# A change to a kernel

A Trainium2 kernel in Tile. Each change is traced through the code before it is run; then its result is given, and at the end why.

## The inputs

From the reference program:

~~~python
D_MODEL = 1024
BATCH = 1
SEQ = 2048
DEPTH = 1
DEC_BATCH = 8
DEC_SEQ = 4
PAST_LEN = 2048
PAGE_SIZE = 128
ATT_HEAD_DIM = 64
ATT_HEADS = (D_MODEL // 2) // ATT_HEAD_DIM
ATT_KV_HEADS = ATT_HEADS // 4
ATT_GROUP = ATT_HEADS // ATT_KV_HEADS
ATT_WIDTH = ATT_HEADS * ATT_HEAD_DIM
WINDOW = 128
NUM_BUCKETS = 32
MAX_DISTANCE = 128
HG_KEY = 128
HG_VAL = 128
HG_HEADS = (D_MODEL // 2) // HG_VAL
HG_WIDTH = HG_HEADS * HG_VAL
HG_FDIM = HG_HEADS * HG_KEY
HG_CHUNK = 64
MIX_WIDTH = ATT_WIDTH + HG_WIDTH
D_FF = ((8 * D_MODEL // 3 + 127) // 128) * 128
CONV_W = 3
RMS_EPS = 1e-6
SPLITS = (ATT_WIDTH, ATT_KV_HEADS * ATT_HEAD_DIM, ATT_KV_HEADS * ATT_HEAD_DIM,
          HG_FDIM, HG_FDIM, HG_WIDTH, HG_WIDTH)
PROJ_WIDTH = sum(SPLITS)
SPLIT_IDX = [sum(SPLITS[:i + 1]) for i in range(len(SPLITS) - 1)]
kernel_name = 'hymba_swa_sink_hgrn2_convffn_step'
_first_inputs = setup_inputs
_narrow_inputs = setup_inputs
~~~

The reference program's inputs, by name, type and shape:

~~~text
x_prompt: float32 [1, 2048, 1024]
x_sample: float32 [8, 4, 1024]
cache_k_win: float32 [1, 8, 128, 2, 64]
cache_v_win: float32 [1, 8, 128, 2, 64]
state_hgrn: float32 [1, 8, 4, 128, 128]
state_conv: float32 [1, 8, 2, 2816]
norm1_g: float32 [1, 1024]
w_in: float32 [1, 1024, 2816]
attn_sinks: float32 [1, 8]
rel_bias: float32 [32, 8]
lb_gamma: float32 [2, 512]
attn_out_g: float32 [1, 512]
hg_out_g: float32 [1, 512]
w_out: float32 [1, 1024, 1024]
norm2_g: float32 [1, 1024]
w_ffn_in: float32 [1, 1024, 5632]
conv_w: float32 [1, 3, 2816]
conv_b: float32 [1, 2816]
w_ffn_out: float32 [1, 2816, 1024]
final_g: float32 [1024]
~~~

## The kernel

This version passes the check below. Parts that the changes do not touch are left out, as marked.

~~~python
from contextlib import ExitStack
import numpy as np
import concourse.bass as bass
import concourse.tile as tile
from concourse import mybir
from concourse._compat import with_exitstack
F32 = mybir.dt.float32
F32R = mybir.dt.float32r
I32 = mybir.dt.int32
AF = mybir.ActivationFunctionType
ALU = mybir.AluOpType
AX = mybir.AxisListType
P = 128
SEQ = 2048
NS = 32
KT = 8
NH = 4
DFF = 2816
NFF = DFF // P
EPS = 1e-6
# ... lines 21 to 27 stand in the diff
    if _g:
        F_ORDER += [(f"w_fo{_g - 1}", _v, 512) for _v in range(4)]
    F_ORDER += [("w_fi", 4 * _g + 2, 1024), ("w_fi", 4 * _g + 3, 1024)]
F_LAST = [(f"w_fo{NFF // 2 - 1}", _v, 512) for _v in range(4)]
XTRA = 544
TQ = [512, 512, 512, 544]
BLK = [[(0, 512)]] * 3 + [[(0, 272), (272, 272)]]
V_N1, V_N2, V_NF, V_AG, V_HG, V_LB, V_CW, V_CB, V_SK, V_SR = 0, 8, 16, 24, 28, 32, 40, 106, 128, 136
V_N = 137
# ... lines 37 to 40 left out
def hybrid_step(ctx, tc, ins, outs):
# ... lines 42 to 44 left out
    cst = ctx.enter_context(tc.tile_pool(name="cst", bufs=1))
    wp = ctx.enter_context(tc.tile_pool(name="wp", bufs=2))
    xp = ctx.enter_context(tc.tile_pool(name="xp", bufs=1))
    sp = ctx.enter_context(tc.tile_pool(name="sp", bufs=1))
    pg = ctx.enter_context(tc.tile_pool(name="pg", bufs=1, space=bass.MemoryType.PSUM))
    pm = ctx.enter_context(tc.tile_pool(name="pm", bufs=1, space=bass.MemoryType.PSUM))
    dp = ctx.enter_context(tc.tile_pool(name="dp", bufs=1, space=bass.MemoryType.DRAM))
    NX, NA, NB, NL = 48, 8, 7, 4
    NRAW, NPAIR = 2, 3
    def xx(shape, name, dt=F32):
        return xp.tile(shape, dt, tag="xx", name=name, bufs=NX)
    def ta(shape, name, dt=F32):
        return xp.tile(shape, dt, tag="ta", name=name, bufs=NA)
    def tb(shape, name, dt=F32):
        return xp.tile(shape, dt, tag="tb", name=name, bufs=NB)
    def ld(shape, name, dt=F32):
        return xp.tile(shape, dt, tag="ld", name=name, bufs=NL)
# ... lines 62 to 72 stand in the diff
    def hilo(src, hi, lo):
        act(hi, src, AF.Copy)
        dve.tensor_tensor(out=lo, in0=src, in1=hi.bitcast(F32), op=ALU.subtract)
    order = []
    for half in range(2):
        for q in (2 * half, 2 * half + 1):
            order += [("w_in", u, 1024) for u in A_ORDER]
        for q in (2 * half, 2 * half + 1):
            order += [("w_out", u, 1024) for u in range(KT)]
        order += F_ORDER + F_LAST * (1 + half)
    wtiles = {}
# ... lines 84 to 139 stand in the diff
            n += 1
            for x in names:
                step(x)
        if n > 1:
            drained.append((names, n))
    drained = []
    vec = cst.tile([P, V_N], F32, tag="vec", name="vec")
# ... lines 147 to 149 left out
    ident = con[:, C_ID:C_ID + P]
# ... lines 151 to 155 left out
    def rms_rstd(acc, q, dim, name, pcs=None):
        r = tb([P, TQ[q]], f"rs_{name}")
        for o, n in (BLK[q] if pcs is None else pcs):
            ps = mbank([P, n], f"ss_{name}")
            nc.tensor.matmul(ps, lhsT=ones, rhs=acc[:, o:o + n], start=True, stop=True)
            act(r[:, o:o + n], ps, AF.Ln, scale=1.0 / dim, bias=epsc)
# ... lines 162 to 197 stand in the diff
    def load_x(q, k, alloc=ld):
        t = alloc([P, TQ[q]], f"xr{q}_{k}_")
        nc.sync.dma_start(t, ins[f"x{q}"][:, k, :])
        return t
    def norm1_sum(q):
# ... lines 203 to 213 stand in the diff
    lanes["n"].append(norm1(0))
    drain("n")
    xraw.clear()
    lmask = cst.tile([P, 64 * 7 + P], I32, tag="lmask", name="lmask")
    nc.sync.dma_start(lmask, ins["lmask"])
    one_b = xx([32, 392], "one_b")
    nc.sync.dma_start(one_b, ins["one_b"])
    msk_b = xx([8, 384], "msk_b")
    nc.sync.dma_start(msk_b, ins["msk_b"])
# ... lines 223 to 245 stand in the diff
        for z in range(2):
            nc.sync.dma_start(sel[z], ins["sel"][:, 4 * z:4 * z + 4, :])
        sps = mbank([P, 132], "sps")
        for h in range(8):
            nc.tensor.matmul(sps, lhsT=sel[h // 4][:, h % 4, :], rhs=bias[h // 2][0:4, h % 2, 0:132],
# ... lines 251 to 280 left out
    dve.tensor_scalar(out=lbt[:, 2, :], in0=lm, scalar1=1.0, scalar2=None, op0=ALU.subtract)
    ctail = cst.tile([P, NFF, 2], F32, tag="ctail", name="ctail")
    nc.gpsimd.memset(ctail, 0.0)
    cst_s = cst.tile([P, NFF, 8, 2], F32, tag="cst_s", name="cst_s")
    nc.sync.dma_start(cst_s, ins["conv_s"])
    kprev = [None]
# ... lines 287 to 299 stand in the diff
        st = {}
        st["k"] = kh, kl = xx([P, T], f"kh{q}", F32R), xx([P, T], f"kl{q}", F32R)
        vt = st["vt"] = xx([P, T], f"vt{q}")
        st["kraw"] = sp.tile([P, P + NS], F32, tag="kraw", name="kraw", bufs=1) if q == 3 else None
        for u in range(6):
            if u == 2:
                drain("a")
                qo = st["qo"] = xp.tile([P, 4, T], F32, tag="qo", name=f"qo{q}", bufs=1)
            w = take("w_in", u, P)
            for o, n, ps in prod(q, "w_in", u, w, xn[q], "ga"):
                if u == 0:
                    hi, lo = kh[:, o:o + n], kl[:, o:o + n]
# ... lines 312 to 323 left out
    def attention(q, st):
        (kh, kl), vt, qo = st["k"], st["vt"], st["qo"]
        kj = kprev[0]
        vp = []
        def pad_v(j):
# ... lines 329 to 335 stand in the diff
            vp.append(v)
        if kj is not None:
            for t, s in zip(kj, (kh, kl)):
# ... lines 339 to 348 left out
        def scores(j, kv):
            has = not (q == 0 and j == 0)
            nk = 256 if has else P
            if j == 0:
                kc = kj if has else (kh[:, 0:P], kl[:, 0:P])
            else:
                kc = (kh[:, (j - 1) * P:(j + 1) * P], kl[:, (j - 1) * P:(j + 1) * P])
            vb = [vlast if j == 0 else vp[j - 1], vp[j]] if has else [vp[j]]
# ... lines 357 to 362 stand in the diff
                for c2 in range(2):
                    c = 2 * hp + c2
                    for i, (a, b) in enumerate(((qh, kc[0]), (qh, kc[1]), (ql, kc[0]))):
                        nc.tensor.matmul(sps_[:, c2, :], lhsT=a[r, c, :], rhs=b[r, :],
# ... lines 367 to 435 stand in the diff
                dve.tensor_copy(t[:, 0:P], s[:, 384:512].bitcast(F32))
# ... lines 437 to 443 stand in the diff
            attention_sample(qo, st["kraw"], vt, bias_s)
            yield
# ... lines 446 to 451 stand in the diff
        for c in range(4):
            t = xx([P, TQ[q]], f"mix{q}_{c}")
# ... lines 454 to 459 stand in the diff
        nc.sync.dma_start(outs["nks"], kraw[:, P:P + NS])
        nc.sync.dma_start(outs["nvs"], vt[:, 512:544])
        qbd = xx([P, 8, 4, 2, 4], "qbd")
        dve.memset(qbd, 0.0)
        for kv in range(2):
# ... lines 465 to 477 left out
        vs = xx([NS, P], "vs")
        act(vs, vps, AF.Copy)
        ops = obank([P, 8, 4, 2, 4], "opss")
        for z in range(2):
            sps_ = sbank([P, 160], "spss")
            for b in range(4):
                lq = qbd[:, 4 * z + b].rearrange("p t v c -> p (t v c)")
                nc.tensor.matmul(sps_[32 * b:32 * b + 32, 0:P], lhsT=lq, rhs=ck[z][:, b, :], start=True, stop=True)
# ... lines 486 to 499 stand in the diff
            dve.tensor_tensor(out=den, in0=den, in1=es, op=ALU.add)
            dve.reciprocal(den, den)
            dve.tensor_scalar(out=p_, in0=p_, scalar1=den, scalar2=None, op0=ALU.mult)
            t1 = mbank([P, P], "t1")
            nc.tensor.transpose(t1, p_[:, 0:P], ident)
# ... lines 505 to 514 left out
        for kv in range(2):
# ... lines 516 to 518 left out
    def val_proj(q):
        xh, xl = xn[q]
        vh = [xx([P, 512], f"vh{q}{j}") for j in range(4)]
        if q == 3:
            vh.append(xx([NS, 512], "vhs"))
        for g in range(2):
            ws = [take("w_in", 6 + 2 * g + kh, 256, kh == 0) for kh in range(2)]
            for j, v in enumerate(vh):
# ... lines 527 to 529 left out
                gemm(ps, [(xh[k][:, c], xl[k][:, c], ws[k // 4][0][:, k % 4, :], ws[k // 4][1][:, k % 4, :])
                          for k in range(KT)])
                act(v[:, 256 * g:256 * g + 256], ps, AF.Copy)
                if j == len(vh) - 1:
# ... lines 534 to 566 stand in the diff
        T = TQ[q]
# ... lines 568 to 574 stand in the diff
        dve.tensor_tensor(out=qf, in0=qf, in1=qs[:, 1:T:2], op=ALU.mult)
        kk = sg
        dve.tensor_scalar(out=kk, in0=sg, scalar1=nml, scalar2=oml, op0=ALU.mult, op1=ALU.add)
        qfs = None
        if q == 3:
# ... lines 580 to 586 stand in the diff
            e = ta([P, 512], "lev")
            ev, cv_, qv, kv_ = bview(e, b), bview(cb, b), bview(qs, b), bview(kk, b)
            n = 512 // (2 * b)
            dve.tensor_tensor(out=ev, in0=cv_, in1=cv_[:, :, 0:1, b - 1:b].to_broadcast([P, n, 2, b]), op=ALU.subtract)
            act(ev[:, :, 1, :], ev[:, :, 1, :], AF.Exp)
            act(ev[:, :, 0, :], ev[:, :, 0, :], AF.Exp, scale=-1.0)
            lev[b] = e
        def level2(b):
            ev, qv, kv_ = bview(lev[b], b), bview(qs, b), bview(kk, b)
            dve.tensor_tensor(out=ev[:, :, 1, :], in0=ev[:, :, 1, :], in1=qv[:, :, 1, :], op=ALU.mult)
            dve.tensor_tensor(out=ev[:, :, 0, :], in0=ev[:, :, 0, :], in1=kv_[:, :, 0, :], op=ALU.mult)
        def pairs(b):
            ps = mbank([P, 4, 64], "lps")
            for c in range(4):
                if b == 1:
                    l, r = kk[:, c * P:(c + 1) * P], qf[:, c * 64:c * 64 + 64]
                else:
                    l = lev[b][:, c * P:(c + 1) * P]
                    r = bview(l, b, P)[:, :, 1, :]
                nc.tensor.matmul(ps[:, c, :], lhsT=l, rhs=r, start=True, stop=True)
            li = LEVELS.index(b) if b > 1 else 6
            m = lmask[:, 64 * li:64 * li + 64].rearrange("p (n b) -> p n b", b=b)
            dve.copy_predicated(out=A.rearrange("p c (n two b) -> p c n two b", two=2, b=b)[:, :, :, 1, :],
                                mask=m.unsqueeze(1).to_broadcast([P, 4, 64 // b, b]),
# ... lines 611 to 638 stand in the diff
            cs8 = cb[:, 512:544].rearrange("p (b t) -> p b t", t=4)
            dve.tensor_tensor(out=ke[:, 512:544].rearrange("p (b t) -> p b t", t=4),
                              in0=cs8[:, :, 3:4].to_broadcast([P, 8, 4]), in1=cs8, op=ALU.subtract)
        act(ke, ke, AF.Exp)
        ebl = small([P, 12], "ebl")
        act(ebl[:, 0:4], cb4[:, :, P - 1], AF.Exp)
        if q == 3:
# ... lines 646 to 668 stand in the diff
        for c in range(4):
            nc.tensor.matmul(ups[:, c, :], lhsT=kt[:, c, :], rhs=vh[c][:, hv], start=True, stop=True)
        ss = [state[h]]
        sm = ta([P, 3, P], "smid")
# ... lines 673 to 682 left out
        ops = obank([P, 4, P], "oph")
        for c in range(4):
            nc.tensor.matmul(ops[:, c, :], lhsT=vh[c][:, hv], rhs=A[:, c, :], start=True, stop=ss[c] is None)
            if ss[c] is not None:
                nc.tensor.matmul(ops[:, c, :], lhsT=ss[c], rhs=qe[:, c * P:(c + 1) * P], start=False, stop=True)
        osq = tb([P, T], "osq")
        act(osq[:, :512], ops.rearrange("p c t -> p (c t)"), AF.Square)
# ... lines 690 to 708 stand in the diff
        act(ev[:, :, 1, :], ev[:, :, 1, :], AF.Exp)
        act(ev[:, :, 0, :], ev[:, :, 0, :], AF.Exp, scale=-1.0)
        dve.tensor_tensor(out=ev[:, :, 1, :], in0=ev[:, :, 1, :], in1=bview(qs[:, w], 2, NS)[:, :, 1, :], op=ALU.mult)
        dve.tensor_tensor(out=ev[:, :, 0, :], in0=ev[:, :, 0, :], in1=bview(kk[:, w], 2, NS)[:, :, 0, :], op=ALU.mult)
        ps = mbank([NS, 64], "lpss")
        nc.tensor.matmul(ps[:, 0:16], lhsT=e, rhs=ev[:, :, 1, :], start=True, stop=True)
        nc.tensor.matmul(ps[:, 16:32], lhsT=kk[:, w], rhs=qfs, start=True, stop=True)
        nc.tensor.matmul(ps[:, 32:64], lhsT=kk[:, w], rhs=qs[:, w], start=True, stop=True)
        A = small([NS, NS], "amats", 1)
        dve.memset(A, 0.0)
        dve.copy_predicated(out=bview(A, 2, NS)[:, :, 1, :], mask=lmask[0:NS, 320:336].rearrange("p (n b) -> p n b", b=2),
# ... lines 720 to 729 stand in the diff
        for z in range(2):
            nc.sync.dma_start(s0[z], ins["st"][:, h, 4 * z:4 * z + 4, :])
            for b in range(4):
                bb = 4 * z + b
                nc.tensor.matmul(ops_s[:, 4 * bb:4 * bb + 4], lhsT=s0[z][:, b, :],
                                 rhs=qe[:, 512 + 4 * bb:516 + 4 * bb], start=False, stop=(bb == 7))
        for z in range(2):
            vm = ta([NS, 4, P], "vm")
            dve.tensor_tensor(out=vm, in0=vs[:, hv].unsqueeze(1).to_broadcast([NS, 4, P]),
                              in1=bm[:, 4 * z:4 * z + 4].unsqueeze(2).to_broadcast([NS, 4, P]), op=ALU.mult)
            ups = mbank([P, 4, P], "upss")
            nc.tensor.matmul(ups.rearrange("p b v -> p (b v)"), lhsT=kt, rhs=vm.rearrange("p b v -> p (b v)"),
                             start=True, stop=True)
            for b in range(4):
                dve.scalar_tensor_tensor(out=s0[z][:, b, :], in0=s0[z][:, b, :], scalar=ebl[:, 4 + 4 * z + b:5 + 4 * z + b],
                                         in1=ups[:, b, :], op0=ALU.mult, op1=ALU.add)
            nc.sync.dma_start(outs["nss"][:, h, 4 * z:4 * z + 4, :], s0[z])
        return ops_s
    bm = cst.tile([NS, 8], F32, tag="bm", name="bm")
# ... lines 749 to 784 stand in the diff
    def norm2(q):
        x2[q] = ([], [])
        return norm_hilo(q, "n2", x1[q].__getitem__, KT, V_N2, 1024, x2[q])
    def ffn_in(qs, gi, gj, j):
        wa = take("w_fi", 2 * j, P)
# ... lines 790 to 793 left out
        yt = xp.tile([P, 4, TQ[qs[1]]], F32R, tag="qo", name=f"yq{j}", bufs=1) if gj == 1 else None
        for qi, q in enumerate(qs):
            if len(x2[q][0]) < KT:
                drain("n")
            T = TQ[q]
# ... lines 799 to 820 left out
            if gj == 0:
                hi, lo = ta([P, T], "fyh", F32R), ta([P, T], "fyl", F32R)
            else:
                hi, lo = yt[:, 2 * qi, :T], yt[:, 2 * qi + 1, :T]
# ... lines 825 to 832 left out
    fi = [0]
    def ffn_out(qs, gi, ys, sums=False):
        G = len(ys)
        for v in range(4):
            wh, wl = take(f"w_fo{gi}", v, 256)
            for qi, q in enumerate(qs):
                for u2 in range(2):
# ... lines 840 to 846 stand in the diff
                        dve.tensor_tensor(out=t, in0=t, in1=ps, op=ALU.add)
                    if sums:
                        accs["nf", q] = add_square(accs.get(("nf", q)), x1[q][2 * v + u2], "nf")
            done()
# ... lines 851 to 857 stand in the diff
                                     op0=ALU.mult, op1=ALU.mult)
            nc.sync.dma_start(outs[f"y{q}"][:, k, :], x[k])
# ... lines 860 to 867 stand in the diff
        qa, qb = 2 * half, 2 * half + 1
# ... lines 869 to 881 stand in the diff
        pend = None
        last = NFF // 2 - 1
        for gi in range(last + 1):
            ys = [ffn_in(qs, gi, 0, 2 * gi)]
            if pend is not None:
# ... lines 887 to 890 left out
            pend = (gi, ys)
        if half == 0:
            drain("n")
            lanes["n"].append(norm1(2))
            ffn_out(qs, *pend, sums=True)
            drain("n")
# ... lines 897 to 901 left out
    drain("n")
    nc.sync.dma_start(outs["ncp"], ctail)
    nc.sync.dma_start(outs["ncs"], cst_s)
    if drained:
        print("drained", drained)
def _buckets(n):
    n = np.maximum(n, 0)
    nf = np.maximum(n, 1).astype(np.float32)
# ... lines 910 to 940 left out
    return con, lm, onehot.astype(np.float32), msk, sel, bm, np.ascontiguousarray(np.eye(P, dtype=np.float32)[::-1])
# ... lines 942 to 944 left out
def _layout(i):
# ... lines 946 to 951 left out
    qa = [np.concatenate([w[:, 64 * c:64 * c + 64], w[:, 256 + 64 * c:320 + 64 * c]], 1) for c in range(4)]
# ... lines 953 to 957 left out
    for h in range(4):
        units.append(_tile_k(fh[:, P * h:P * h + P]))
        units.append(_tile_k(qh[:, P * h:P * h + P]))
    for h in range(4):
        units.append(_tile_k(gh[:, P * h:P * h + P]))
# ... lines 963 to 969 stand in the diff
    for j in range(NFF):
        units.append(_tile_k(wf[:, P * j:P * j + P]))
        units.append(_tile_k(wf[:, DFF + P * j:DFF + P * j + P]))
# ... lines 973 to 980 left out
    sink = i["attn_sinks"][0]
# ... lines 982 to 1004 left out
def _unlayout(o):
    y = np.concatenate([o[f"y{q}"] for q in range(4)], 2).transpose(2, 1, 0).reshape(SEQ + NS, 1024)
    def kv(t):
# ... lines 1008 to 1031 left out
    return tuple(np.ascontiguousarray(t, dtype=np.float32) for t in res)
~~~

## The check

Each version is built for the chip and then run in the instruction-level simulator with its race detector on. The run must end, and the outputs must be finite and agree with the reference within bounds. A version can fail by a data race, a semaphore race, a deadlock, NaN or inf, wrong values, a read of memory that it has not written, or a refusal by the build. The simulator fills memory that was never written with NaN and refuses most reads of bytes that still belong to an earlier tile. Tile gives a tile its slot at its first write; tiles of one tag take their slots in the order in which the code first writes them, while other ready work may be reordered; a deadlock over slots is found when the kernel is built. The race detector takes semaphore waits and drains, with what follows from them, as order. Queue order serves between TensorE's matmuls and transposes, except in the row-tile case below; on another engine it does not order a compute instruction's write after an earlier compute instruction's read, whatever the distance. It also counts as data races, when nothing orders them, two engines on one PSUM bank and 32-partition quadrant, reads included; two matmuls from different row tiles of one tiling mode into one bank and quadrant; and two Pool instructions in which different Q7 cores both read or both write the same 16 partitions, the cores being counted from each operand's start partition. A wait on an engine's compute instruction covers its earlier compute instructions. Most reads of SBUF or PSUM bytes last written under another tensor's name are refused, padding included.

## Change 1, to the kernel above

~~~diff
--- before.py
+++ after.py
@@ -21,7 +21,8 @@
 NEG = -1.0e30
 LEVELS = (64, 32, 16, 8, 4, 2)
 GROUPS = (2,) * 11
-A_ORDER = (6, 7, 8, 9, 10, 11, 0, 1, 2, 3, 4, 5, 12, 13, 18, 19, 14, 15, 20, 21, 16, 17)
+A_ORDER = (6, 7, 8, 9, 10, 11, 12, 13, 0, 1, 2, 3, 4, 5, 14, 15, 16, 17, 18, 19, 20, 21)
+MIX_ORDER = (4, 5, 0, 1, 2, 3, 6, 7)
 F_ORDER = []
 for _g in range(NFF // 2):
     F_ORDER += [("w_fi", 4 * _g, 1024), ("w_fi", 4 * _g + 1, 1024)]
@@ -62,11 +63,11 @@
     def gbank(shape, name):
         return pg.tile(shape, F32, tag="g", name=name, bufs=2)
     def sbank(shape, name):
-        return pm.tile(shape, F32, tag="s", name=name, bufs=2)
+        return mbank(shape, name)
     def obank(shape, name):
         return pm.tile(shape, F32, tag="o", name=name, bufs=2)
     def mbank(shape, name):
-        return pm.tile(shape, F32, tag="m", name=name, bufs=2)
+        return pm.tile(shape, F32, tag="m", name=name, bufs=4)
     ctx.enter_context(tc.manual_schedule(engines=ENG))
     def small(shape, name, bufs=4):
         return sp.tile(shape, F32, tag="s_" + name, name=name, bufs=bufs)
@@ -84,56 +85,75 @@
     raws = {}
     wnext = {"load": 0, "split": 0, "take": 0, "done": 0}
     def load_weights(upto):
-        while wnext["load"] < min(upto, wnext["split"] + NRAW, len(order)):
+        while wnext["load"] < min(upto, wnext["split"] - len(halves) + NRAW, len(order)):
             i = wnext["load"]
             name, u, n = order[i]
             raws[i] = wp.tile([P, 1024], F32, tag="raw", name=f"wr{i}", bufs=NRAW)
             nc.sync.dma_start(raws[i][:, :n], ins[name][u])
             wnext["load"] += 1
+    def split_lo():
+        while halves:
+            raw, hi, lo = halves.pop(0)
+            dve.tensor_tensor(out=lo, in0=raw, in1=hi.bitcast(F32), op=ALU.subtract)
     def prefetch(upto):
         load_weights(len(order))
         while wnext["split"] < min(upto, wnext["done"] + NPAIR, len(order)):
             i = wnext["split"]
             n = order[i][2]
+            if i not in raws:
+                split_lo()
+                load_weights(len(order))
             hi = wp.tile([P, 1024], F32R, tag="hl", name=f"wh{i}", bufs=2 * NPAIR)
             lo = wp.tile([P, 1024], F32R, tag="hl", name=f"wl{i}", bufs=2 * NPAIR)
-            hilo(raws.pop(i)[:, :n], hi[:, :n], lo[:, :n])
+            raw = raws.pop(i)
+            act(hi[:, :n], raw[:, :n], AF.Copy)
+            halves.append((raw[:, :n], hi[:, :n], lo[:, :n]))
             wtiles[i] = (hi, lo)
             wnext["split"] += 1
-            load_weights(len(order))
+        load_weights(len(order))
+    halves = []
     def take(name, u, width, first=True):
         i = wnext["take"]
         assert order[i][:2] == (name, u), (order[i], name, u)
         if first:
             wnext["done"] = i
         prefetch(i + 1)
+        if i == wnext["split"] - 1:
+            split_lo()
         wnext["take"] += 1
         n = order[i][2]
         return tuple(t[:, :n].rearrange("p (k f) -> p k f", f=width) for t in wtiles.pop(i))
     def done():
         wnext["done"] = wnext["take"]
-    def gemm(out, terms):
+    def gemm(out, terms, pause=None):
         n = 3 * len(terms)
         i = 0
         for wh, wl, xh, xl in terms:
             for a, b in ((wh, xh), (wh, xl), (wl, xh)):
                 nc.tensor.matmul(out, lhsT=a, rhs=b, start=(i == 0), stop=(i == n - 1))
                 i += 1
+                if pause is not None and 2 * i == n:
+                    pause()
     lanes = {"a": [], "h": [], "n": []}
     width = {"a": 1, "h": 2, "n": 1}
     def step(lane):
         for g in lanes[lane][:width[lane]]:
             if next(g, "end") == "end":
                 lanes[lane].remove(g)
-    rate = {"a": 1.0, "h": 1.0, "n": 2.0}
+    rate = {"a": 1.0, "h": 1.0, "n": 1.0}
     credit = {"a": 0.0, "h": 0.0, "n": 0.0}
-    def tick():
-        prefetch(wnext["take"] + 2)
-        for lane in ("a", "h", "n"):
+    def advance(*names):
+        for lane in names:
             credit[lane] += rate[lane]
             while credit[lane] >= 1.0:
                 credit[lane] -= 1.0
                 step(lane)
+    def pause():
+        split_lo()
+        advance("a", "n")
+    def tick():
+        prefetch(wnext["take"] + 2)
+        advance("h", "n")
     def drain(*names):
         n = 0
         while any(lanes[x] for x in names):
@@ -162,36 +182,48 @@
             act(r[:, o:o + n], r[:, o:o + n], AF.Exp, scale=-0.5)
         return r
     def add_square(acc, x, name):
+        t = (xx if acc is None and name not in ("an", "n1 ") else tb)([P, x.shape[1]], f"sq_{name.strip()}")
+        act(t, x, AF.Square)
         if acc is None:
-            acc = (tb if name == "an" else xx)([P, x.shape[1]], f"acc_{name}")
-            act(acc, x, AF.Square)
-        else:
-            t = tb([P, x.shape[1]], f"sq_{name}")
-            act(t, x, AF.Square)
-            dve.tensor_tensor(out=acc, in0=acc, in1=t, op=ALU.add)
+            return [t]
+        sum_squares(acc)
+        acc.append(t)
         return acc
+    def sum_squares(acc):
+        if len(acc) > 1:
+            t = acc.pop()
+            dve.tensor_tensor(out=acc[0], in0=acc[0], in1=t, op=ALU.add)
+        return acc[0]
     accs = {}
-    def squares(q, key, get, n, per=2):
+    def squares(q, key, get, n, per=2, name=None):
         acc = None
         for k in range(n):
-            acc = add_square(acc, get(k), key)
+            acc = add_square(acc, get(k), name or key)
             if k % per == per - 1 and k < n - 1:
                 yield
-        accs[key, q] = acc
-        yield
-    def norm_hilo(q, key, get, n, goff, dim, dst, per=2):
-        r = rms_rstd(accs.pop((key, q)), q, dim, f"{key}{q}")
-        yield
-        for k in range(n):
-            h = tb([P, TQ[q]], f"h_{key}{q}")
-            dve.scalar_tensor_tensor(out=h, in0=get(k), scalar=vec[:, goff + k:goff + k + 1], in1=r,
-                                     op0=ALU.mult, op1=ALU.mult)
-            hi = xx([P, TQ[q]], f"hi_{key}{q}_{k}_", F32R)
-            lo = xx([P, TQ[q]], f"lo_{key}{q}_{k}_", F32R)
-            hilo(h, hi, lo)
-            dst[0].append(hi)
-            dst[1].append(lo)
-            if k % per == per - 1:
+            accs[key, q] = acc
+        sum_squares(acc)
+        yield
+    def norm_hilo(q, key, get, n, goff, dim, dst, per=2, inplace=False):
+        r = rms_rstd(sum_squares(accs.pop((key, q))), q, dim, f"{key}{q}")
+        yield
+        pend = None
+        for k in range(n + 1):
+            if k < n:
+                x = get(k)
+                h = x if inplace else tb([P, TQ[q]], f"h_{key}{q}")
+                dve.scalar_tensor_tensor(out=h, in0=x, scalar=vec[:, goff + k:goff + k + 1], in1=r,
+                                         op0=ALU.mult, op1=ALU.mult)
+                hi = xx([P, TQ[q]], f"hi_{key}{q}_{k}_", F32R)
+                act(hi, h, AF.Copy)
+            if pend is not None:
+                h0, hi0 = pend
+                lo = xx([P, TQ[q]], f"lo_{key}{q}_{k - 1}_", F32R)
+                dve.tensor_tensor(out=lo, in0=h0, in1=hi0.bitcast(F32), op=ALU.subtract)
+                dst[0].append(hi0)
+                dst[1].append(lo)
+            pend = (h, hi)
+            if k % per == per - 1 and k < n - 1:
                 yield
     xn = {}
     xraw = {}
@@ -203,11 +235,11 @@
         if q == 0:
             xraw[0] = [load_x(q, k, xx) for k in range(KT)]
             return squares(q, "n1", xraw[0].__getitem__, KT)
-        return squares(q, "n1", lambda k: load_x(q, k), KT)
+        return squares(q, "n1", lambda k: load_x(q, k), KT, name="n1 " if q == 2 else "n1")
     def norm1(q):
         xn[q] = ([], [])
         get = xraw[q].__getitem__ if q == 0 else lambda k: load_x(q, k)
-        return norm_hilo(q, "n1", get, KT, V_N1, 1024, xn[q])
+        return norm_hilo(q, "n1", get, KT, V_N1, 1024, xn[q], inplace=True)
     lanes["n"].append(norm1_sum(0))
     prefetch(2)
     drain("n")
@@ -223,23 +255,30 @@
     anti = xx([P, P], "anti")
     nc.sync.dma_start(anti, ins["anti"])
     scr = dp.tile([8, 384], F32, tag="scr", name="scr")
-    rps = mbank([8, 384], "rps")
-    nc.tensor.matmul(rps, lhsT=one_b[:, 384:392], rhs=one_b[:, :384], start=True, stop=True)
-    rsb = xx([8, 384], "rsb")
-    dve.tensor_tensor(out=rsb, in0=rps, in1=msk_b, op=ALU.add)
-    nc.sync.dma_start(scr, rsb)
     bias = []
-    for h2 in range(4):
-        hk = xx([P, 2, 256], "hk")
-        s0 = scr[0:1, 0:256]
-        nc.sync.dma_start(hk, bass.AP(tensor=s0.tensor, offset=s0.offset + 2 * h2 * 384,
-                                      ap=[[1, P], [384, 2], [1, 256]]))
-        bps = mbank([P, 2, 256], "bps")
-        nc.tensor.matmul(bps.rearrange("p a b -> p (a b)"), lhsT=anti, rhs=hk.rearrange("p a b -> p (a b)"),
-                         start=True, stop=True)
-        bt = cst.tile([P, 2, 256], F32, tag=f"bias{h2}", name=f"bias{h2}")
-        dve.tensor_copy(bt, bps)
-        bias.append(bt)
+    def build_bias():
+        rps = mbank([8, 384], "rps")
+        nc.tensor.matmul(rps, lhsT=one_b[:, 384:392], rhs=one_b[:, :384], start=True, stop=True)
+        rsb = xx([8, 384], "rsb")
+        dve.tensor_tensor(out=rsb, in0=rps, in1=msk_b, op=ALU.add)
+        nc.sync.dma_start(scr, rsb)
+        hks = []
+        for h2 in range(4):
+            hk = xx([P, 2, 256], "hk")
+            s0 = scr[0:1, 0:256]
+            nc.sync.dma_start(hk, bass.AP(tensor=s0.tensor, offset=s0.offset + 2 * h2 * 384,
+                                          ap=[[1, P], [384, 2], [1, 256]]))
+            hks.append(hk)
+        yield
+        yield
+        for h2 in range(4):
+            bps = mbank([P, 2, 256], "bps")
+            nc.tensor.matmul(bps.rearrange("p a b -> p (a b)"), lhsT=anti, rhs=hks[h2].rearrange("p a b -> p (a b)"),
+                             start=True, stop=True)
+            bt = cst.tile([P, 2, 256], F32, tag=f"bias{h2}", name=f"bias{h2}")
+            dve.tensor_copy(bt, bps)
+            bias.append(bt)
+            yield
     def bias_sample():
         bias_s = xx([P, 2, 160], "bias_s")
         sel = [ld([4, 4, P], "sel") for _ in range(2)]
@@ -287,13 +326,15 @@
     vprev = [None]
     state = [None] * NH
     mixt = {}
+    ready = set()
     vhs = {}
     gates = {}
-    def prod(q, name, u, w, src, pname):
+    def prod(q, name, u, w, src, pname, hook=pause):
         xh, xl = src
         for o, n in BLK[q]:
             ps = gbank([P, n], pname)
-            gemm(ps, [(w[0][:, k, :], w[1][:, k, :], xh[k][:, o:o + n], xl[k][:, o:o + n]) for k in range(KT)])
+            gemm(ps, [(w[0][:, k, :], w[1][:, k, :], xh[k][:, o:o + n], xl[k][:, o:o + n]) for k in range(KT)],
+                 hook if o == 0 else None)
             yield o, n, ps
     def att_proj(q):
         T = TQ[q]
@@ -329,7 +370,7 @@
             vtp = mbank([P, P], "vtp")
             nc.tensor.transpose(vtp, vt[:, j * P:(j + 1) * P], ident)
             v = xx([P, 8, 64], "vpad", F32R)
-            dve.memset(v.bitcast(F32), 0.0)
+            nc.gpsimd.memset(v.bitcast(F32), 0.0)
             src = vtp.rearrange("p (a d) -> p a d", a=2)
             act(v[:, 0:4:3, :], src, AF.Copy)
             dve.tensor_tensor(out=v[:, 4:8:3, :], in0=src, in1=v[:, 0:4:3, :].bitcast(F32), op=ALU.subtract)
@@ -357,6 +398,10 @@
             qh, ql = qhl[j]
             r = slice(64 * kv, 64 * kv + 64)
             mx = small([P, 4], "mx")
+            ngm = small([P, 4], "ngm")
+            den = small([P, 4], "den")
+            es = small([P, 4], "es")
+            sink = vec[:, V_SK + 4 * kv:V_SK + 4 * kv + 4]
             pt = []
             for hp in range(2):
                 sps_ = sbank([P, 2, nk], "sps")
@@ -367,69 +412,72 @@
                                          start=(i == 0), stop=(i == 2))
                 p_ = ta([P, 2, nk], "pp")
                 h0 = 4 * kv + 2 * hp
-                dve.tensor_tensor(out=p_, in0=sps_, in1=bias[h0 // 2][:, :, 256 - nk:256], op=ALU.add)
-                dve.tensor_reduce(out=mx[:, 2 * hp:2 * hp + 2], in_=p_, axis=AX.X, op=ALU.max)
+                for c2 in range(2):
+                    c = 2 * hp + c2
+                    dve.tensor_tensor_reduce(out=p_[:, c2, :], in0=sps_[:, c2, :],
+                                             in1=bias[h0 // 2][:, c2, 256 - nk:256], scale=1.0,
+                                             scalar=sink[:, c:c + 1], op0=ALU.add, op1=ALU.max,
+                                             accum_out=mx[:, c:c + 1])
                 pt.append(p_)
-            sink = vec[:, V_SK + 4 * kv:V_SK + 4 * kv + 4]
-            ngm = small([P, 4], "ngm")
-            dve.tensor_tensor(out=mx, in0=mx, in1=sink, op=ALU.max)
             dve.tensor_scalar(out=ngm, in0=mx, scalar1=-1.0, scalar2=None, op0=ALU.mult)
-            den = small([P, 4], "den")
-            es = small([P, 4], "es")
             dve.tensor_tensor(out=es, in0=sink, in1=mx, op=ALU.subtract)
             act(es, es, AF.Exp)
             for c in range(4):
                 act(pt[c // 2][:, c % 2, :], pt[c // 2][:, c % 2, :], AF.Exp, bias=ngm[:, c:c + 1],
                     accum_out=den[:, c:c + 1])
+            return j, kv, pt, vb, nk, den, es
+        def scale(u):
+            j, kv, pt, vb, nk, den, es = u
             dve.tensor_tensor(out=den, in0=den, in1=es, op=ALU.add)
             dve.reciprocal(den, den)
             for c in range(4):
                 dve.tensor_scalar(out=pt[c // 2][:, c % 2, :], in0=pt[c // 2][:, c % 2, :],
                                   scalar1=den[:, c:c + 1], scalar2=None, op0=ALU.mult)
             return j, kv, pt, vb, nk
-        def flip(u):
+        opsd = {}
+        def flip(u, kb):
             j, kv, pt, vb, nk = u
-            ts = []
-            for kb in range(nk // P):
-                tp = mbank([P, 4, P], "tp")
-                for c in range(4):
-                    nc.tensor.transpose(tp[:, c, :], pt[c // 2][:, c % 2, kb * P:(kb + 1) * P], ident)
-                th = tb([P, 4, P], "th", F32R)
-                tl = tb([P, 4, P], "tl", F32R)
-                act(th, tp, AF.Copy)
-                dve.tensor_tensor(out=tl, in0=tp, in1=th.bitcast(F32), op=ALU.subtract)
-                ts.append((th, tl))
-            return u + (ts,)
-        opsd = {}
-        def values(u):
-            j, kv, pt, vb, nk, ts = u
-            if kv == 0:
+            tp = mbank([P, 4, P], "tp")
+            for c in range(4):
+                nc.tensor.transpose(tp[:, c, :], pt[c // 2][:, c % 2, kb * P:(kb + 1) * P], ident)
+            th = tb([P, 4, P], "th", F32R)
+            tl = tb([P, 4, P], "tl", F32R)
+            act(th, tp, AF.Copy)
+            dve.tensor_tensor(out=tl, in0=tp, in1=th.bitcast(F32), op=ALU.subtract)
+            return u, kb, th, tl
+        def values(f):
+            (j, kv, pt, vb, nk), kb, th, tl = f
+            last = nk // P - 1
+            if kv == 0 and kb == 0:
                 opsd[j] = obank([P, 4, P], "ops")
             ops = opsd[j].rearrange("p a d -> p (a d)")
-            for kb, (th, tl) in enumerate(ts):
-                vf = vb[kb].rearrange("p a d -> p (a d)")
-                vh, vl = vf[:, P * kv:P * kv + P], vf[:, 256 + P * kv:256 + P * kv + P]
-                for i, (a, b) in enumerate(((vh, th), (vh, tl), (vl, th))):
-                    nc.tensor.matmul(ops, lhsT=a, rhs=b.rearrange("p a d -> p (a d)"),
-                                     start=(kv == 0 and kb == 0 and i == 0),
-                                     stop=(kv == 1 and kb == len(ts) - 1 and i == 2))
-            if kv == 1:
-                act(qo[:, :, j * P:(j + 1) * P], opsd[j], AF.Copy)
+            vf = vb[kb].rearrange("p a d -> p (a d)")
+            vh, vl = vf[:, P * kv:P * kv + P], vf[:, 256 + P * kv:256 + P * kv + P]
+            for i, (a, b) in enumerate(((vh, th), (vh, tl), (vl, th))):
+                nc.tensor.matmul(ops, lhsT=a, rhs=b.rearrange("p a d -> p (a d)"),
+                                 start=(kv == 0 and kb == 0 and i == 0), stop=(kv == 1 and kb == last and i == 2))
+            if kv == 1 and kb == last:
+                act(qo[:, :, j * P:(j + 1) * P], opsd.pop(j), AF.Copy)
         prev = None
+        pend = None
         for j in range(4):
             for kv in range(2):
+                if pend is not None:
+                    values(pend)
                 if prev is not None:
-                    prev = flip(prev)
+                    pend = flip(prev, 0)
                 cur = scores(j, kv)
                 yield
-                if prev is not None:
-                    values(prev)
+                if pend is not None:
+                    values(pend)
+                    pend = flip(prev, 1) if prev[4] > P else None
+                prev = scale(cur)
                 if kv == 1 and j < 3:
                     split_q(j + 1)
                     pad_v(j + 1)
-                prev = cur
                 yield
-        prev = flip(prev)
+        values(pend)
+        pend = flip(prev, 0)
         if q < 3:
             kprev[0] = tuple(sp.tile([P, 256], F32R, tag="kj", name=f"kj{q}", bufs=2) for _ in range(2))
             for t, s in zip(kprev[0], (kh, kl)):
@@ -437,7 +485,10 @@
             vprev[0] = sp.tile([P, 8, 64], F32R, tag="vlast", name="vlast", bufs=1)
             dve.tensor_copy(vprev[0], vp[3].bitcast(F32))
         yield
-        values(prev)
+        values(pend)
+        pend = flip(prev, 1)
+        yield
+        values(pend)
         yield
         if q == 3:
             bias_s = bias_sample()
@@ -446,6 +497,7 @@
         acc = None
         for c in range(4):
             acc = add_square(acc, qo[:, c, :], "an")
+        acc = sum_squares(acc)
         yield
         r = rms_rstd(acc, q, 512, f"an{q}")
         yield
@@ -454,6 +506,7 @@
             dve.scalar_tensor_tensor(out=t, in0=qo[:, c, :], scalar=vec[:, V_AG + c:V_AG + c + 1], in1=r,
                                      op0=ALU.mult, op1=ALU.mult)
             mixt[q, c] = t
+            ready.add((q, c))
     def attention_sample(qo, kraw, vt, bias_s):
         nc.sync.dma_start(outs["nkp"], kraw[:, 0:P])
         nc.sync.dma_start(outs["nvp"], vt[:, 384:512])
@@ -486,14 +539,14 @@
                 nc.tensor.matmul(sps_[32 * b:32 * b + 32, P:160], lhsT=lq, rhs=kraw[:, P:P + NS], start=True, stop=True)
             p_ = xx([P, 160], "pps")
             dve.tensor_tensor(out=p_, in0=sps_, in1=bias_s[:, z, :], op=ALU.add)
-            mx = small([P, 1], "mxs")
+            mx = small([P, 1], "mxs", 2)
             sink = vec[:, V_SR:V_SR + 1]
             dve.tensor_reduce(out=mx, in_=p_, axis=AX.X, op=ALU.max)
             dve.tensor_tensor(out=mx, in0=mx, in1=sink, op=ALU.max)
-            ngm = small([P, 1], "ngms")
+            ngm = small([P, 1], "ngms", 2)
             dve.tensor_scalar(out=ngm, in0=mx, scalar1=-1.0, scalar2=None, op0=ALU.mult)
-            es = small([P, 1], "ess")
-            den = small([P, 1], "dens")
+            es = small([P, 1], "ess", 2)
+            den = small([P, 1], "dens", 2)
             dve.tensor_tensor(out=es, in0=sink, in1=mx, op=ALU.subtract)
             act(es, es, AF.Exp)
             act(p_, p_, AF.Exp, bias=ngm, accum_out=den)
@@ -534,33 +587,48 @@
                     done()
                 if j % 2 == 1:
                     tick()
+                else:
+                    pause()
         vhs[q] = vh
     def bview(t, b, w=512):
         return t[:, :w].rearrange("p (n two b) -> p n two b", two=2, b=b)
-    def fq_proj(q, h):
+    def head_proj(q, h):
         T = TQ[q]
         sg = xx([P, T], "sg")
         qs = xx([P, T], "qs")
         w = take("w_in", 10 + 2 * h, P)
         for o, n, ps in prod(q, "w_in", 0, w, xn[q], "gf"):
-            act(sg[:, o:o + n], ps, AF.Sigmoid)
+            act(sg[:, o:o + n], ps, AF.Copy)
         done()
         tick()
         w = take("w_in", 11 + 2 * h, P)
         for o, n, ps in prod(q, "w_in", 0, w, xn[q], "gq"):
             act(qs[:, o:o + n], ps, AF.Sigmoid)
+            if o == 0:
+                act(sg, sg, AF.Sigmoid)
             dve.tensor_tensor(out=qs[:, o:o + n], in0=ps, in1=qs[:, o:o + n], op=ALU.mult)
         lanes["h"].append(hgrn(q, h, sg, qs))
         done()
         tick()
+    def gated(q, h, get):
+        if (q, 4 + h) in mixt:
+            t = mixt[q, 4 + h]
+            g = tb([P, TQ[q]], f"gt{q}")
+            get(g)
+            dve.tensor_tensor(out=t, in0=t, in1=g, op=ALU.mult)
+            ready.add((q, 4 + h))
+        else:
+            t = mixt[q, 4 + h] = xx([P, TQ[q]], f"mix{q}_{4 + h}")
+            get(t)
     def gate_proj(q, h):
         w = take("w_in", 18 + h, P)
-        t = xx([P, TQ[q]], f"mix{q}_{4 + h}")
-        for o, n, ps in prod(q, "w_in", 0, w, xn[q], "gg"):
-            act(t[:, o:o + n], ps, AF.Sigmoid)
-            dve.scalar_tensor_tensor(out=t[:, o:o + n], in0=ps, scalar=vec[:, V_HG + h:V_HG + h + 1],
-                                     in1=t[:, o:o + n], op0=ALU.mult, op1=ALU.mult)
-        mixt[q, 4 + h] = t
+        def get(g):
+            for o, n, ps in prod(q, "w_in", 0, w, xn[q], "gg"):
+                act(g[:, o:o + n], ps, AF.Sigmoid)
+                dve.scalar_tensor_tensor(out=g[:, o:o + n], in0=ps, scalar=vec[:, V_HG + h:V_HG + h + 1],
+                                         in1=g[:, o:o + n], op0=ALU.mult, op1=ALU.mult)
+        gated(q, h, get)
+        nc.scalar.preload_act_table_set("natural_log_exp_and_others")
         done()
         tick()
     def hgrn(q, h, sg, qs):
@@ -568,7 +636,9 @@
         vh = vhs[q]
         lbc, oml, nml = lbt[:, 0, h:h + 1], lbt[:, 1, h:h + 1], lbt[:, 2, h:h + 1]
         cb = xx([P, T], "cb")
+        nc.scalar.preload_act_table_set("natural_log_exp_and_others")
         act(cb, sg, AF.Ln, scale=oml, bias=lbc)
+        yield
         dve.tensor_tensor_scan(out=cb, data0=reset[:, :T], data1=cb, initial=0.0, op0=ALU.mult, op1=ALU.add)
         qf = tb([P, T // 2], "qf")
         dve.tensor_scalar(out=qf, in0=sg[:, 1:T:2], scalar1=oml, scalar2=lbc, op0=ALU.mult, op1=ALU.add)
@@ -580,7 +650,7 @@
             qfs = small([P, 16], "qfs", 2)
             dve.tensor_copy(qfs, qf[:, 256:272])
         A = xx([P, 4, P], "amat")
-        dve.memset(A, 0.0)
+        nc.gpsimd.memset(A, 0.0)
         yield
         lev = {}
         def level(b):
@@ -611,28 +681,17 @@
                                 data=ps.rearrange("p c (n b) -> p c n b", b=b))
         pairs(1)
         level(64)
-        level(32)
-        level2(64)
-        level2(32)
-        yield
-        pairs(64)
-        pairs(32)
-        level(16)
-        level(8)
-        level2(16)
-        level2(8)
-        yield
-        pairs(16)
-        pairs(8)
-        level(4)
-        level(2)
-        level2(4)
+        yield
+        for b in LEVELS[1:]:
+            if b < 32:
+                pairs(4 * b)
+            level2(2 * b)
+            level(b)
+            yield
+        pairs(4)
         level2(2)
-        yield
-        pairs(4)
-        pairs(2)
         cb4 = cb[:, :512].rearrange("p (c t) -> p c t", t=P)
-        ke = xx([P, T], "ke")
+        ke = ta([P, T], "ke")
         dve.tensor_tensor(out=ke[:, :512].rearrange("p (c t) -> p c t", t=P), in0=cb4[:, :, P - 1:P].to_broadcast([P, 4, P]),
                           in1=cb4, op=ALU.subtract)
         if q == 3:
@@ -646,23 +705,31 @@
             act(ebl[:, 4:12], cs8[:, :, 3], AF.Exp)
         lvs = None
         if q == 3:
-            lvs = small([P, NS], "levs", 1)
+            lvs = small([P, NS], "levs", 2)
             ev, cv_ = bview(lvs, 2, NS), bview(cb[:, 512:544], 2, NS)
             dve.tensor_tensor(out=ev, in0=cv_, in1=cv_[:, :, 0:1, 1:2].to_broadcast([P, 8, 2, 2]), op=ALU.subtract)
         qe = cb
         act(qe, cb, AF.Exp)
+        yield
+        pairs(2)
         dve.tensor_tensor(out=ke, in0=ke, in1=kk, op=ALU.mult)
         dve.tensor_tensor(out=qe, in0=qe, in1=qs, op=ALU.mult)
-        yield
         ps = mbank([P, 4, P], "lps0")
         for c in range(4):
             nc.tensor.matmul(ps[:, c, :], lhsT=kk[:, c * P:(c + 1) * P], rhs=qs[:, c * P:(c + 1) * P], start=True, stop=True)
         dve.copy_predicated(out=A, mask=lmask[:, 448:448 + P].unsqueeze(1).to_broadcast([P, 4, P]), data=ps)
+        yield
         ktp = mbank([P, 4, P], "ktp")
         for c in range(4):
             nc.tensor.transpose(ktp[:, c, :], ke[:, c * P:(c + 1) * P], ident)
         kt = tb([P, 4, P], "kt")
         act(kt, ktp, AF.Copy)
+        kts = None
+        if q == 3:
+            ktp = mbank([NS, P], "ktps")
+            nc.tensor.transpose(ktp, ke[:, 512:544], ident)
+            kts = ta([NS, P], "kts")
+            act(kts, ktp, AF.Copy)
         yield
         ups = mbank([P, 4, P], "ups")
         hv = slice(h * P, (h + 1) * P)
@@ -690,19 +757,18 @@
         pcs = [(0, 512)]
         if q == 3:
             nc.sync.dma_start(outs["nsp"][:, h, :], state[h])
-            ops_s = hgrn_sample(h, kk, qs, qfs, lvs, ke, qe, ebl, vh[4])
+            ops_s = hgrn_sample(h, kk, qs, qfs, lvs, kts, qe, ebl, vh[4])
             act(osq[:, 512:544], ops_s, AF.Square)
             pcs.append((512, NS))
         yield
         r = rms_rstd(osq, q, 128, f"hn{q}{h}", pcs)
-        dve.tensor_tensor(out=r[:, :512], in0=ops.rearrange("p c t -> p (c t)"), in1=r[:, :512], op=ALU.mult)
-        if q == 3:
-            dve.tensor_tensor(out=r[:, 512:544], in0=ops_s, in1=r[:, 512:544], op=ALU.mult)
-        while (q, 4 + h) not in mixt:
-            yield
-        t = mixt[q, 4 + h]
-        dve.tensor_tensor(out=t, in0=t, in1=r, op=ALU.mult)
-    def hgrn_sample(h, kk, qs, qfs, e, ke, qe, ebl, vs):
+        yield
+        def get(t):
+            dve.tensor_tensor(out=t[:, :512], in0=ops.rearrange("p c t -> p (c t)"), in1=r[:, :512], op=ALU.mult)
+            if q == 3:
+                dve.tensor_tensor(out=t[:, 512:544], in0=ops_s, in1=r[:, 512:544], op=ALU.mult)
+        gated(q, h, get)
+    def hgrn_sample(h, kk, qs, qfs, e, kt, qe, ebl, vs):
         w = slice(512, 544)
         hv = slice(h * P, (h + 1) * P)
         ev = bview(e, 2, NS)
@@ -720,10 +786,6 @@
                             data=ps[:, 0:16].rearrange("p (n b) -> p n b", b=2))
         dve.copy_predicated(out=A[:, 1:NS:2], mask=lmask[0:NS, 384:400], data=ps[:, 16:32])
         dve.copy_predicated(out=A, mask=lmask[0:NS, 448:480], data=ps[:, 32:64])
-        ktp = mbank([NS, P], "ktps")
-        nc.tensor.transpose(ktp, ke[:, w], ident)
-        kt = ta([NS, P], "kts")
-        act(kt, ktp, AF.Copy)
         s0 = [ld([P, 4, P], "s0") for _ in range(2)]
         ops_s = sbank([P, NS], "ophs")
         nc.tensor.matmul(ops_s, lhsT=vs[:, hv], rhs=A, start=True, stop=False)
@@ -749,36 +811,49 @@
     nc.sync.dma_start(bm, ins["bm"])
     def mixer(q, ahead=None):
         val_proj(q)
-        fq_proj(q, 0)
+        if q == 0:
+            lanes["n"].append(build_bias())
+        head_proj(q, 0)
+        head_proj(q, 1)
         att_proj(q)
-        fq_proj(q, 1)
-        gate_proj(q, 0)
-        gate_proj(q, 1)
         if ahead is not None:
             lanes["n"].append(norm1_sum(ahead))
-        fq_proj(q, 2)
-        gate_proj(q, 2)
-        gate_proj(q, 3)
-        fq_proj(q, 3)
+        head_proj(q, 2)
+        head_proj(q, 3)
+        for h in range(NH):
+            gate_proj(q, h)
     x1 = {}
+    mhl = {}
+    def split_mix(q):
+        mh, ml = mhl[q] = ([], [])
+        pend = None
+        for k in MIX_ORDER + (None,):
+            if k is not None:
+                t = mixt.pop((q, k))
+                mh.append(xx([P, TQ[q]], f"mh{q}{k}", F32R))
+                act(mh[-1], t, AF.Copy)
+            if pend is not None:
+                t0, h0 = pend
+                ml.append(xx([P, TQ[q]], f"ml{q}", F32R))
+                dve.tensor_tensor(out=ml[-1], in0=t0, in1=h0.bitcast(F32), op=ALU.subtract)
+            pend = (t, mh[-1])
+            if len(ml) % 2 == 1:
+                yield
     def mixer_out(q):
         t = []
-        mh, ml = [], []
-        for k in range(KT):
-            mh.append(xx([P, TQ[q]], f"mh{q}{k}", F32R))
-            ml.append(xx([P, TQ[q]], f"ml{q}{k}", F32R))
-            hilo(mixt.pop((q, k)), mh[k], ml[k])
         acc = None
         for u in range(KT):
             xr = ld([P, TQ[q]], f"xo{q}_{u}")
             nc.sync.dma_start(xr, ins[f"x{q}"][:, u, :])
             t.append(xx([P, TQ[q]], f"x1_{q}{u}"))
             w = take("w_out", u, P)
-            for o, n, ps in prod(q, "w_out", u, w, (mh, ml), "go"):
+            for o, n, ps in prod(q, "w_out", u, w, mhl[q], "go"):
                 dve.tensor_tensor(out=t[u][:, o:o + n], in0=xr[:, o:o + n], in1=ps, op=ALU.add)
             acc = add_square(acc, t[u], "n2")
             done()
             tick()
+        sum_squares(acc)
+        del mhl[q]
         x1[q] = t
         accs["n2", q] = acc
     x2 = {}
@@ -840,7 +915,7 @@
                     f = slice(u2 * P, u2 * P + P)
                     for o, n in BLK[q]:
                         fi[0] += 1
-                        ps = (sbank, obank, mbank)[fi[0] % 3]([P, n], "fpo")
+                        ps = (mbank, mbank, obank)[fi[0] % 3]([P, n], "fpo")
                         gemm(ps, [(wh[:, j, f], wl[:, j, f], ys[j][qi][0][:, o:o + n], ys[j][qi][1][:, o:o + n])
                                   for j in range(G)])
                         t = x1[q][2 * v + u2][:, o:o + n]
@@ -851,7 +926,7 @@
             tick()
     def final(q):
         x = x1[q]
-        r = rms_rstd(accs.pop(("nf", q)), q, 1024, f"fin{q}")
+        r = rms_rstd(sum_squares(accs.pop(("nf", q))), q, 1024, f"fin{q}")
         yield
         for k in range(KT):
             dve.scalar_tensor_tensor(out=x[k], in0=x[k], scalar=vec[:, V_NF + k:V_NF + k + 1], in1=r,
@@ -860,8 +935,14 @@
             if k % 2 == 1:
                 yield
     def apart(*gens):
+        gens = list(gens)
         while gens:
             gens = [g for g in gens if next(g, "end") != "end"]
+            step("a")
+            step("h")
+    def until(q):
+        while any((q, k) not in ready for k in range(KT)):
+            drained.append("mix")
             step("a")
             step("h")
     for half in range(2):
@@ -869,13 +950,13 @@
         mixer(qa, qb)
         apart(norm1(qb))
         mixer(qb)
-        while any((qa, k) not in mixt for k in range(KT)):
-            drained.append("mix")
-            step("a")
-            step("h")
+        until(qa)
+        apart(split_mix(qa))
         mixer_out(qa)
         lanes["n"].append(norm2(qa))
-        drain("a", "h", "n")
+        until(qb)
+        drain("n")
+        apart(split_mix(qb))
         mixer_out(qb)
         lanes["n"].append(norm2(qb))
         qs = (qa, qb)
@@ -963,7 +1044,8 @@
     a["w_in"] = np.stack(units)
     wo = i["w_out"][0]
     rows = [np.concatenate([wo[64 * c:64 * c + 64], wo[256 + 64 * c:320 + 64 * c]], 0) for c in range(4)]
-    wo = np.concatenate(rows + [wo[512:]], 0)
+    rows += [wo[512 + P * h:640 + P * h] for h in range(4)]
+    wo = np.concatenate([rows[k] for k in MIX_ORDER], 0)
     a["w_out"] = np.stack([_tile_k(wo[:, P * u:P * u + P]) for u in range(KT)])
     wf = i["w_ffn_in"][0]
     units = []
~~~

### Trace

1. Hunks in order.
- `A_ORDER` reordered; `MIX_ORDER` added.
- `sbank` folds into tag "m", now `bufs=4`.
- Weight split deferred through `halves` and `split_lo` (tags "raw", "hl"); `gemm` gains a mid-group `pause`; the "n" lane steps in both `pause` and `tick`.
- `add_square` defers its add; name "n1 " puts the accumulator in "tb"; `norm_hilo` pipelines `lo`, in place for norm1.
- Bias construction becomes the generator `build_bias`.
- Attention: memsets move to GpSimd, `tensor_tensor_reduce`, `scale` split off, `flip` and `values` per `kb`.
- `head_proj`, `gated`, table preloads, `hgrn` re-yielded, `ke` moved to "ta", `kts` earlier, "levs" gets 2 slots.
- `mixer` order, `split_mix`, `until`, `ready`; `w_out` rows permuted; `fpo` bank rotation.

2. PSUM. "g" 2 + "o" 2 + "m" 4 = 8 banks, equal to the earlier 2+2+2+2.

3. Take order. `mixer` takes 6..9, 10,11, 12,13, 0..5, 14..17, 18..21. This equals the new `A_ORDER`, so the assert in `take` holds.

4. Is `lo` written before a matmul reads it? `if i == wnext["split"] - 1: split_lo()` covers the newest weight. With split at i+2, weight i could still be in `halves` only if both splits fell without a `split_lo` between them. `load` is capped at `split - len(halves) + 2`, so two halves can be pending. Steady state: the tick after weight i-1 has take=i and splits up to i+1; weight i was split one tick earlier, and the `pause` in the gemm of i-1 flushed it. In `val_proj`: take 6 and 7 each flush; `done` sets take=2; `pause` runs; the tick splits indices 2 and 3, both pending, if not split at the j=1 tick. At j=1, done=0 and upto=4 give min(4,3)=3, so index 2 splits then and the j=2 `pause` flushes it. For q<3 the j=3 tick splits index 3 only; take(2) leaves it, take(3) flushes it. Closed.

5. Same question in `ffn_out`, whose gemm has no hook. Let the w_fo units be F0..F3 at i..i+3. The tick before F0 leaves split=i+2 with i+1 pending. take(i) does not flush; i was flushed by the previous `pause`. The tick after F0 has take=i+1 and wants i+2. `load` was capped at (i+2)-1+2=i+3, so raw i+2 is loaded, no flush happens, and `halves` holds i+1 and i+2 with split=i+3. take(i+1): `prefetch(i+2)` splits nothing, and i+1 differs from split-1=i+2, so `split_lo` is skipped. This needs the exact state at the start, checked next.

6. State entering `ffn_out`. `ffn_in` takes w_fi 2j and 2j+1 at lines partly left out (790-793, 799-832), including where its `done` and `tick` stand. The conclusion in step 5 is tested without them. Any entry state: after take(i), either split=i+1 with `halves` empty, or split≥i+2. Case A, empty with split=i+1: `done` makes done=take=i+1. The printed lines show `done()` at line 850 and `tick()` heading the next hunk, in the v loop. The tick runs `prefetch(i+3)`, limit min(i+3, i+4)=i+3. Its first `load_weights` loads up to i+3 exclusive, so raws i+1 and i+2 exist, both split, both pending. take(i+1) sees split-1=i+2 and does not flush. Case B, split=i+2: `halves` holds i+1, perhaps i too, or is empty. With i+1 alone pending, step 5 applies; with i pending too, the matmuls of i itself already find its `lo` unwritten. With it empty, the tick splits i+2 alone, take(i+1) is sound; the next tick has load cap (i+3)-1+2=i+4, splits i+3 without a flush, and take(i+2) finds `lo` unwritten. Case split=i+3 cannot precede take(i), since upto was take+2.

7. Does anything else flush inside `ffn_out`? `tick` runs `prefetch` and `advance("h", "n")`. `prefetch` flushes only under `if i not in raws`. In the failing ticks, the trailing `load_weights` of the earlier `prefetch` had one pending half and so cap split+1, which loads exactly the next raw; the condition is false. The lane generators (`norm1`, `norm2`, `final`) do not call `split_lo`. The hunk at 840-846 prints the gemm call with no `pause` argument, and lines 851 onward show only `tick()` and `def final`. So in the first `ffn_out` (gi=0, after `ffn_in(qs, 1, 0, 2)`), the matmuls `(wl, xh)` for v=1 or v=2 are traced before the `tensor_tensor` that writes `wl`. The write is traced at the following tick: with two pending, cap is split-2+2, the next raw is missing, and `split_lo` runs then, after the reads.

8. What follows. The `lo` tile was made by `wp.tile(... tag="hl", name=f"wl{i}")` and has no write before the read in program order. Dependencies follow that order, so the matmul reads come first and the DVE write waits on them. The bytes read were never written under `wl{i}`; its "hl" slot holds an earlier weight by then. A slot is given at first write, so the builder could also object to a read of an unplaced tile; the Trainium skill does not say. The printed fault is a read of unwritten or foreign bytes.

9. Earlier places. `mixer_out` and `prod` users flush at mid-gemm, before the next take. `build_bias` is queued after `val_proj(0)` and needs 3 steps to its first bias and 7 to end; two `head_proj` calls give 4 pauses and 4 ticks, 8 steps, so `bias` is full before attention. `scr` is a DRAM tile written, then read through its own tensor, as moved code.

10. Softmax. `scalar=sink[:, c:c + 1]` with `op1=ALU.max` seeds the maximum; any row maximum used in both `ngm` and `es` cancels. One input is in PSUM, which is legal. In the loop, at j=0, kv=1: `flip(prev,0)`, values, then `nk`=128 gives `pend=None`. At j=1, kv=0, flip (0,1) kb 0 is also last and copies `qo`. The tail flips kb 0 then 1. Groups open and close properly.

11. `head_proj`: the copied `sg` is complete for both blocks before `act(sg, sg, AF.Sigmoid)`, which runs once at o=0. `hgrn` levels: b=32 does level2(64), level(32); b=16 pairs(64); b=8 pairs(32); b=4 pairs(16); b=2 pairs(8), level2(4), level(2); then pairs(4), level2(2), pairs(2). Each pair follows its level2. `split_mix` appends in `MIX_ORDER`, matching the host rows, and the `None` trip writes the eighth `ml`.

12. Slot pressure. "o" has 2 banks shared by `opsd` and two `hgrn` lanes holding `oph` one yield longer; "tb" has 7 slots now also holding deferred squares and `gt`. A cycle is possible, but it depends on interleaving through omitted lines and is not shown.

13. Weighing. The unflushed `lo` in `ffn_out` is certain on every entry state and ranks first. A slot deadlock or a builder refusal would come earlier but is only possible. The forecast is a failure by reading `wl` bytes not yet written under that name.

Verdict before the run: it reads memory that it has not written, or goes out of bounds (chance of passing: 6 in 100).

### Result

The version read memory that it had not written, or went out of bounds.

~~~text
RuntimeError: Attempt to read data for sbuf tensor wl67_5440 (id: 839) accessed memory that's potentially conflicting with
  - wh65_5299 (line 106, id: 824)
~~~

## Trying a fix

Step 5 found it. `wl67` is w_fo0's v=1 unit, index i+1 with i=66; its bytes conflict with the earlier `wh65`. `take` must flush whenever weight i is among the pending last `len(halves)` splits, which cures every caller, `val_proj` included.

~~~diff
--- before.py
+++ after.py
@@ -119,5 +119,5 @@
             wnext["done"] = i
         prefetch(i + 1)
-        if i == wnext["split"] - 1:
+        if i >= wnext["split"] - len(halves):
             split_lo()
         wnext["take"] += 1
~~~

`halves` is filled in split order and always emptied whole, so `split - len(halves)` is the oldest pending index. The new test holds exactly when weight i still lacks `lo`, and the subtraction is then traced before any matmul on it. No tile or slot is added; some flushes come earlier, others are skipped when nothing is pending. The remaining risk is a second fault in the later half, sample attention, `hgrn_sample` or the reference comparison, which the stop at weight 67 hid. Chance of passing: 82 in 100.

The patched version passed the check.

The pass confirms that testing for a pending weight in `take` is enough, though it says nothing of a chip. The patch cures the fault: each taken weight has its `lo` written before `gemm` reads it. It gives up a little of the deferral, as a pending weight's subtraction now falls at its `take` in `ffn_out`. The `val_proj` hand-over to `head_proj` was not tested alone.

## Why change 1 failed

The rule comes from the code and the message: each `lo` must be written under its own name before `gemm` reads it. The kernel before the change kept it because `hilo` wrote both halves inside `prefetch`. By the code, a chip would multiply stale bytes as the low part and give wrong sums (not run).

The trace in hindsight. Steps 5 to 7 decided it; step 6 covered the omitted `ffn_in` lines by cases.

Step 4, "take 6 and 7 each flush", is false for q=0: `prefetch(2)` leaves split=2 with both pending, so only the second take flushes, still before the `gemm`. It is false for q=1 too: the last tick of q=0 leaves split two ahead with only unit 7 pending, so taking 6 skips the flush, harmlessly, and taking 7 flushes. Its "`done` sets take=2" is also false: the two takes raise `take` to 2, and `done()` copies that value into `wnext["done"]`.

Its "Closed" is false for q=3: `val_proj` ends on `pause()`, the `tick` after unit 10 splits units 11 and 12 together, and taking 11 skips the flush. The `pause` halfway through that `gemm`, on which step 9 relies, comes after the first reads of its `lo`. That case was not run on its own; the patched version's test in `take` covers it.

Step 8's doubt is settled: the message is a refused read, not a refusal by the build. Step 12's possible cycle did not arise; the patched version keeps those pools and passed.

To carry over. When the write of a prefetched tile is deferred into a pending list, run the counters at every consumer, including those with no flush hook. A flush at the take must run whenever the taken item is still pending, not only when it is the newest.
